# A change to a kernel

A Trainium2 kernel in raw Bass. Each change is traced through the code before it is run; then its result is given, and at the end why.

## The inputs

From the reference program:

~~~python
D_MODEL = 1024
BATCH = 1
SEQ = 256
DEPTH = 2
HEAD_DIM = 64
POOL_WIDTH = D_MODEL // 4
POOL_WINDOWS = (2, 4, 8, 16)
N_POOL_GROUPS = len(POOL_WINDOWS)
POOL_GC = POOL_WIDTH // N_POOL_GROUPS
ATTN_WIDTH = D_MODEL - POOL_WIDTH
N_ATTN_HEADS = ATTN_WIDTH // HEAD_DIM
DIL_PATTERNS = ((128, 1), (512, 4), (2048, 16))
HEADS_PER_PATTERN = N_ATTN_HEADS // len(DIL_PATTERNS)
ROT_DIM = HEAD_DIM // 4
ROPE_THETA = 500000.0
BLK = 128
D_FF = 4 * D_MODEL
PLE_DIM = 256
EPS = 1e-6
DEPTH_2 = 1
GRID_W = 64
CTX_LEN = 256
DN_HEADS = 4
DN_DK = 128
DN_DV = 128
DN_KEY = DN_HEADS * DN_DK
DN_VAL = DN_HEADS * DN_DV
DN_CONV = 3
CHUNK = 64
SC_WIDTH = 512
SC_CONV = 3
FN_GROUPS = 4
FN_GROUP_DIM = 128
FN_WIDTH = FN_GROUPS * FN_GROUP_DIM
N_BRANCH = 3
D_FF_2 = ((8 * D_MODEL // 3 + 255) // 256) * 256
IN_SIZES = (2 * DN_KEY + DN_VAL, DN_VAL, 4 * DN_HEADS, 3 * SC_WIDTH, FN_WIDTH)
N_IN = 2 * DN_KEY + DN_VAL + DN_VAL + 4 * DN_HEADS + 3 * SC_WIDTH + FN_WIDTH
def setup_inputs(seed=0):
    out = dict(first_inputs(seed))
    for name, value in second_inputs(seed + 1).items():
        if name != "x":
            out[name + "_2"] = value
    return out
def setup_inputs(seed=0):
    import zlib
    import numpy as np
    out = dict(_drawn_inputs(seed))
    spreads = {}
    factors = {'norm1': 4.89,
     'pool_scale': 5.317,
     'norm3': 200.0,
     'ctx_2': 34.408,
     'c_ctx_2': 52.512,
     'norm1_g_2': 6.743,
     'dn_onorm_g_2': 178.795,
     'b_gate_2': 8.0,
     'norm2_g_2': 64.0,
     'final_g_2': 28.112,
     'norm2': 7.203,
     'dn_a_log_2': 3.393,
     'dn_dt_bias_2': 3.375,
     'w_fn_out_2': 3.956}
    for name, (base, spread) in spreads.items():
        noise = np.random.default_rng([zlib.crc32(name.encode()), seed]).standard_normal(out[name].shape)
        drawn = base * np.exp(spread * noise) if base else spread * noise
        out[name] = jnp.asarray(drawn.astype(out[name].dtype))
    for name, factor in factors.items():
        out[name] = (out[name] * factor).astype(out[name].dtype)
    return out
~~~

## The kernel

This version passes the check below. Parts that the changes do not touch are left out, as marked.

~~~python
from contextlib import ExitStack
import numpy as np
import concourse.bass as bass
from concourse import mybir
F32 = mybir.dt.float32
F32R = mybir.dt.float32r
I32 = mybir.dt.int32
ALU = mybir.AluOpType
ACT = mybir.ActivationFunctionType
AX = mybir.AxisListType
P = 128
T = 256
TT = T // P
D = 1024
KT = D // P
DEPTH = 2
HEAD = 64
GROUPS = ((128, 1), (512, 4), (2048, 16))
HPG = 4
POOL_WINDOWS = (2, 4, 8, 16)
ROT = HEAD // 4
# ... lines 22 to 29 left out
QSCALE = HEAD ** -0.5
# ... lines 31 to 44 left out
LATE_MODS = 8
ROPE_MOVES = 16 * 4
def const_columns():
    at, out = 0, {}
# ... lines 49 to 58 left out
def const_tables():
# ... lines 60 to 68 left out
    half = ROT // 2
# ... lines 70 to 115 left out
    out, at = {}, DEPTH * LV
# ... lines 117 to 125 left out
FILL = {"ctx": dict(ba=1, norm=2, tok=1, T0=1, T1=1, T2=1, T3=1, P=1, x0=1, u1=1, u3=1, s0=1,
# ... lines 127 to 130 left out
LAT_EXTRA = {"P": [("mod", 16)], "x0": [("mod", 17), ("modr", 8)], "z1": [("modc", 8)],
             "z2": [("mod", 18)], "x2": [("mod", 19), ("modr", 9)], "t2": [("modc", 9)],
             "z3": [("mod", 20)], "x3": [("mod", 21), ("modr", 10)], "t3": [("modc", 10)],
             "z4": [("mod", 22)], "x4": [("mod", 23), ("modr", 11)], "t4": [("modc", 11)]}
# ... lines 135 to 140 left out
        self.full, self.free = full, free
# ... lines 142 to 155 left out
    def bank(self, name):
        return self.uses[name]
# ... lines 158 to 166 left out
def filler(part, step, between=None):
    left = dict(FILL[part])
    def fill(point, most=None):
        for entry in LAT_EXTRA.get(point, []) if between else []:
            between(*entry)
# ... lines 172 to 177 left out
def heads(b):
    return [HPG * g + 2 * b + i for g in range(3) for i in range(2)]
HEADS = heads(0) + heads(1)
CTX_LAYER = 1
# ... lines 182 to 208 stand in the diff
V_ORDER = [x for k, x in ATT[0] if k == "V"]
CAT_ORDER = [2 + x if k == "V" else 0 for k, x in ATT[0] if k in ("V", "pool")]
def up_at(j):
    return 14 + j if j < 2 else 13 + 2 * j
# ... lines 213 to 215 left out
class Stream:
    def __init__(self):
        self.chunks, self.at, self.split, self.direct = [], {}, {}, {}
    def add(self, name, src, n=CH, direct=False):
        self.at[name] = len(self.chunks)
        kind = self.direct if direct else self.split
        kind[name] = len(kind)
        self.chunks.append((name, src, n))
# ... lines 224 to 227 left out
    def piece(self, name, half):
        return (2 * self.split[name] + half) % PIECES
    def pieces(self, name, half=0):
        return 2 * self.split[name] + half + 1
# ... lines 232 to 235 left out
def two_blocks(nc, a, out):
    K, NK = const_columns()
    V, ROWS_A, NV = vec_columns()
    with ExitStack() as ctx:
        def sb(name, shape, dt=F32):
            return ctx.enter_context(nc.sbuf_tensor(name, shape, dt))
        sems = {}
        def S(name):
            if name not in sems:
                sems[name] = ctx.enter_context(nc.semaphore(name))
            return sems[name]
# ... lines 247 to 263 left out
        modc = sb("mod_cols", [P, 48, 2])
# ... lines 265 to 270 left out
        rstd_w = sb("rstd", [P, T + 4])
# ... lines 272 to 277 left out
        in_hi = [yhi[:, k, :] for k in range(4)] + all_hi[4:]
        in_lo = [ylo[:, k, :] for k in range(4)] + all_lo[4:]
        class Arena:
            def __init__(self, at=0):
                self.at = at
            def __call__(self, *shape):
# ... lines 284 to 289 left out
                elif len(shape) == 3:
# ... lines 291 to 321 left out
        banks = Banks([S(f"bank_full{b}") for b in range(8)], [S(f"bank_free{b}") for b in range(8)])
        block = ctx.enter_context(nc.Block())
        def k_all(w, c, n=256):
            return w[:, c:c + n].rearrange("(k p) n -> p k n", p=P)
# ... lines 326 to 330 left out
        ctx_src = [k_all(w_in2, c) for c in (K2, K2 + 256, V2, V2 + 256)]
        def layer_src(layer):
            w_in, w_out = a["w_in"][layer], a["w_out"][layer]
            w_up, w_down = a["w_up"][layer], a["w_down"][layer]
            src = []
# ... lines 336 to 342 stand in the diff
            src += up[0:2]
            for j in range(UPS):
                src += [down[j]] + up[j + 2:j + 3]
            src += [k_all(a["w_ple"][layer], 512 * c, 512) for c in range(2)]
            src += [k_all(a["w_gate"][layer], 256 * c) for c in range(4)]
            assert len(src) == LAYER_CHUNKS
            return src
        post_src = [k_all(w_in2, c) for c in (0, 256, K2, K2 + 256, V2, V2 + 256, Z2, Z2 + 256)]
        post_src += [k_all(w_in2, c + e) for c in (SB2, SC2, SX2, FN2) for e in (0, 256)]
        for b, name in ((2, "w_fn_out_2"), (1, "w_sc_out_2"), (0, "w_dn_out_2")):
            post_src += [k_all(a["w_gate_2"][0], D * b + 256 * c) for c in range(4)]
            post_src += [k_all(a[name][0], 512 * c, 512) for c in range(2)]
        post_src += [k_all(a["w_o_2"][0], 256 * c) for c in range(4)]
        ffn = []
        for j in range(FF2 // 256):
            ffn += [k_all(a["w_ffn_in_2"][0], 256 * j), k_all(a["w_ffn_in_2"][0], FF2 + 256 * j)]
# ... lines 359 to 363 left out
        def add_direct(entries):
            for kind, x in entries:
                if kind in ("mod", "ctx"):
# ... lines 367 to 374 stand in the diff
                if s == 11:
                    add_direct(direct[early:])
                st.add((layer, s), src[s], CH // 2 if s in (46, 47) else CH)
                add_direct(FFN_EXTRA[layer].get(s - 1, []))
        for layer in range(DEPTH):
            layer_stream(layer)
        for l, src in enumerate(post_src):
            st.add(("post", l), src)
            if l == LAST_FILL:
                add_direct(LAT_MODS)
        def chunk(layer, s):
            if s < LAYER_CHUNKS:
                return layer, s
            return (layer + 1, s - LAYER_CHUNKS) if layer + 1 < DEPTH else ("post", s - LAYER_CHUNKS)
        def split_hi(act, name, halves=(0, 1)):
            n = st.width(name)
            for half in halves:
                slot = st.piece(name, half)
                if half == 0:
                    act.wait_ge(landed[st.slot(name)], st.loads(name))
                v = st.pieces(name, half) - PIECES
                if v > 0:
                    act.wait_ge(pieces_done, v)
                nc.scalar.activation(whi[:, slot, 0:n], raw[:, st.slot(name), n * half:n * (half + 1)],
                                     ACT.Copy).then_inc(hi_ready, 1)
        def split_lo(dve, name, halves=(0, 1)):
            n = st.width(name)
            for half in halves:
                slot = st.piece(name, half)
                dve.wait_ge(hi_ready, st.pieces(name, half))
                nc.vector.tensor_tensor(wlo[:, slot, 0:n], raw[:, st.slot(name), n * half:n * (half + 1)],
                                        whi[:, slot, 0:n].bitcast(F32), ALU.subtract).then_inc(lo_ready, 1)
# ... lines 407 to 414 left out
        def project(pe, name, out_tile, kts, act_hi, act_lo, wait_act=None, first=True, last=True):
            n = st.width(name)
            kp = max(kts // 2, 1)
            ms = n // kp // P
            for half in range(2):
                slot = st.piece(name, half)
                pe.wait_ge(lo_ready, st.pieces(name, half))
                for m in range(ms):
                    bank, c = out_tile(m)
                    o = ps[bank][:, c:c + T]
                    for k in range(kp):
                        f = half * kp + k
                        if wait_act and m == 0:
                            wait_act(f)
                        at = k * ms * P + m * P
                        mm = three(pe, o, whi[:, slot, at:at + P], wlo[:, slot, at:at + P],
                                   act_hi[f], act_lo[f],
                                   start=first and half == 0 and k == 0 and c == 0,
                                   stop=last and half == 1 and k == kp - 1)
                mm.then_inc(pieces_done, 1)
        def project_rows(pe, name, first_bank, hi, lo, first, last, half_way):
            for half in range(2):
                slot = st.piece(name, half)
                pe.wait_ge(lo_ready, st.pieces(name, half))
                for n in range(2):
                    w = slice(512 * n, 512 * (n + 1))
                    for t in range(TT):
                        tok = slice(P * t, P * (t + 1))
                        mm = three(pe, ps[first_bank + 2 * n + t][:, :], hi[half][:, tok], lo[half][:, tok],
                                   whi[:, slot, w], wlo[:, slot, w], start=first and half == 0,
                                   stop=last and half == 1)
                    if last and half == 1 and n == 0:
# ... lines 447 to 456 left out
        def project_whole(pe, name, bank, act):
            pe.wait_ge(landed[st.slot(name)], st.loads(name))
            for m in range(2):
                for k in range(KT):
                    at = 256 * k + P * m
# ... lines 462 to 469 stand in the diff
                    o = ps[bank][:, T * t:T * (t + 1)]
                    for k in range(4):
                        f = 4 * half + k
                        mm = three(pe, o, in_hi[f][:, P * t:P * (t + 1)], in_lo[f][:, P * t:P * (t + 1)],
                                   whi[:, slot, 256 * k:256 * (k + 1)], wlo[:, slot, 256 * k:256 * (k + 1)],
                                   start=half == 0 and k == 0 and t == 0, stop=half == 1 and k == 3)
                mm.then_inc(pieces_done, 1)
        def wide(v, n):
            return v.unsqueeze(1).broadcast_to([P, n, T])
# ... lines 479 to 484 left out
        def pair(b):
            return ps[b][:, :].rearrange("p (m t) -> p m t", m=2)
# ... lines 487 to 565 left out
        def pe_delta(pe, part, d_, take, fill):
            lat = part == "lat"
            told = lambda name, n: (S("dn_" + name), n + (CTX_TOLD[name] if lat else 0))
            C = lambda use: banks.claim(pe, f"{part}_{use}", take())
# ... lines 570 to 1012 left out
        L = Arena()
# ... lines 1014 to 1024 left out
        mx, sm, nb, dm, ex, wl, fac = (stat[:, i, :].rearrange("p (g b i q) -> p g b i q", g=3, b=2, i=2)
# ... lines 1026 to 1029 left out
        PADW = 16
        win = [L(2, PADW + T) for _ in range(5)]
# ... lines 1032 to 1047 left out
        early = Arena(after_tables)
# ... lines 1049 to 1079 left out
        def _(pe):
            full = banks.filled
            tr = lambda o, x: nc.tensor.transpose(o, x, ident)
            def mod_columns(j):
                b = banks.bank(f"mod{j}")
                pe.wait_ge(S("mod_copied"), j + 1)
                for i in range(4):
                    mm = tr(ps[b][:, P * i:P * (i + 1)], rows_of(j)[:, P * i:P * (i + 1)])
                full(mm, b)
            def mod_chunk(i, take):
                j, r = i // 2, i % 2
                if r == 0:
                    banks.claim(pe, f"mod{j}", take())
                b = banks.bank(f"mod{j}")
                name = ("mod", i)
                if i == 0:
                    pe.wait_ge(S("small_tables"), 1)
                pe.wait_ge(landed[st.slot(name)], st.loads(name))
                for k in range(4):
                    mm = nc.tensor.matmul(ps[b][32 * k:32 * (k + 1), :], mod_cond[:, 4 * r + k, :],
                                          raw[:, st.slot(name), 512 * k:512 * (k + 1)], start=r == 0, stop=r == 1,
                                          skip_group_check=True)
                mm.then_inc(direct_done, 1)
# ... lines 1103 to 1110 left out
            def features_first(pair_names, src, arrived):
                for c in range(4):
                    arrived(c)
                    b = pair_names(c)
                    for i in range(2):
                        for t in range(TT):
                            at = P * (2 * c + i)
                            mm = tr(ps[b][:, T * i + P * t:T * i + P * (t + 1)], src[:, t, at:at + P])
# ... lines 1119 to 1132 left out
            for layer in range(DEPTH):
                W = lambda use: banks.wait_full(pe, (layer, use))
                low, high = ring([0, 1, 2, 3]), ring([4, 5, 6, 7] if layer else [6, 7, 4, 5])
                CL = lambda use: banks.claim(pe, (layer, use), low())
                C = lambda use: banks.claim(pe, (layer, use), high())
# ... lines 1138 to 1147 left out
                def scores(n):
                    for hd in HEADS[4 * n:4 * n + 4]:
                        wait("qk_ready", 2 * (hd // HPG) + 2, 6)
                        b = CL(f"s{hd}")
                        lo, m = HEAD * (hd % 2), hd // 2
                        qh, kh = q_r[lo:lo + HEAD, m, :], k_r[lo:lo + HEAD, m, :]
                        nc.tensor.matmul(ps[b][:, 0:P], qh[:, 0:P], kh[:, 0:P], start=True, stop=True)
                        full(nc.tensor.matmul(ps[b][:, P:P + T], qh[:, P:T], kh, start=True, stop=True), b)
                for s in range(6):
                    b = C(f"qk{s}")
                    project(pe, (layer, s), lambda m: (b, T * m), KT, in_hi, in_lo,
                            (lambda f: wait("n1_act", f + 1, KT)) if s == 0 else None)
                    if s == 0:
                        wait("side_landed", 16 * 3, 16 * 3)
                        b = CL("p")
                        for k in range(2):
                            for t in range(TT):
                                mm = tr(ps[b][:, T * k + P * t:T * k + P * (t + 1)], p_tok[:, t, P * k:P * (k + 1)])
                        full(mm, b)
                    elif s == 1:
                        ssq("ssq1", 1, CL("ssq1"))
# ... lines 1169 to 1188 stand in the diff
                        full(tr(ps[b][:, 2 * P:3 * P], e[:, 2 * P:3 * P]), b)
                    elif kind == "V":
                        n = V_ORDER.index(x)
                        wait("probT_ready", 2 * n + 2, 12)
                        wait("v_ready", x // 2 + 1, 3)
                        b = CL(f"pv{x}")
                        for i in range(2):
                            hd = 2 * x + i
                            pt = probT[:, T_ORDER.index(hd) % 4, :]
                            vh = v_t[:, :, HEAD * hd:HEAD * (hd + 1)]
                            o = ps[b][HEAD * i:HEAD * (i + 1), :]
                            nc.tensor.matmul(o[:, 0:T], vh[:, 0, :], pt[:, 0:T], start=True, stop=False,
                                             skip_group_check=True)
# ... lines 1202 to 1211 stand in the diff
                        for i in range(2):
# ... lines 1213 to 1222 stand in the diff
                        project_whole(pe, ("ctx", x), banks.claim(pe, f"ctx_c{x}", high()), hc)
                    elif kind == "ba":
                        ctx_beta_alpha(low)
                def cat_ready(f):
# ... lines 1227 to 1229 left out
                def step():
                    s = todo.pop(0)
                    kind, j = KIND.get(s, ("out", s - 10))
                    if kind == "out":
                        b = C(f"out{j}")
                        project(pe, (layer, s), lambda m: (b, T * m), KT, all_hi, all_lo,
                                cat_ready if j == 0 else None)
                    elif kind == "up":
                        b = C(f"up{j}")
                        project(pe, (layer, s), lambda m: (b, T * m), KT, all_hi, all_lo,
                                (lambda f: wait("n2_act", f + 1, KT)) if j == 0 else None)
                        if j == SSQ2_AT:
                            ssq("ssq2", 2, C("ssq2"))
# ... lines 1243 to 1249 left out
                    for kind, x in FFN_EXTRA[layer].get(s, []):
                        if kind == "mod":
                            mod_chunk(x, high)
                        elif kind == "modc":
                            mod_columns(x)
                if layer == CTX_LAYER:
                    pe_delta(pe, "ctx", D_CTX, high, filler("ctx", step))
# ... lines 1257 to 1259 left out
                for c in range(2):
                    for i in range(2):
                        banks.claim(pe, (layer, f"ple{2 * c + i}"), 4 + 2 * c + i)
                    project(pe, (layer, 46 + c), lambda m: (4 + 2 * c + m // 2, T * (m % 2)), 2, tiles(phi, 0, 2), tiles(plo, 0, 2))
# ... lines 1264 to 1267 left out
                for c in range(4):
# ... lines 1269 to 1271 left out
                    project(pe, (layer, 48 + c), lambda m: (b, T * m), KT, all_hi, all_lo,
                            (lambda f: wait("n3_act", f + 1, KT)) if c == 0 else None)
            take = ring(range(8))
            C = lambda use: banks.claim(pe, use, take())
            def sum_tiles(b, src, signal, before, per):
                for k in range(KT):
                    if k % per == 0:
                        pe.wait_ge(S(signal), before + k // per + 1)
                    mm = nc.tensor.matmul(ps[b][:, 0:T], ones, src[:, k, :], start=k == 0, stop=k == KT - 1)
# ... lines 1281 to 1350 left out
            high = ring([4, 5, 6, 7])
# ... lines 1352 to 1367 left out
            for half in range(2):
                for t in range(TT):
                    c = 2 * half + t
                    pe.wait_ge(S("y_cols"), 4 * (half + 1))
# ... lines 1372 to 1376 left out
        def _(act):
            full = lambda use: banks.wait_full(act, use)
            free = lambda ins, b: ins.then_inc(banks.free[b], 1)
            def mod_copy(j):
                act.wait_ge(direct_done, st.direct["mod", 2 * j + 1] + 1)
                nc.scalar.activation(rows_of(j), ps[banks.bank(f"mod{j}")][:, :], ACT.Copy).then_inc(S("mod_copied"), 1)
# ... lines 1383 to 1413 left out
            act.dma_start(w_ba[:, :, :], k_all(w_in2, BA2, 16)).then_inc(S("w_ba_landed"), 16)
# ... lines 1415 to 1422 left out
            for layer in range(DEPTH):
# ... lines 1424 to 1426 left out
                done = lambda s: act.wait_ge(pieces_done, st.pieces((layer, s), 1))
# ... lines 1428 to 1449 left out
                if layer:
                    split_hi(act, chunk(layer, 1))
                if layer == CTX_LAYER:
# ... lines 1453 to 1455 left out
                nc.scalar.activation(phi[:, :, :], pair(b), ACT.Copy).then_inc(S("p_hi"), 1)
                for s in range(6):
                    if s:
                        split_hi(act, chunk(layer, s + 1))
                    done(s)
                    if s == 1:
# ... lines 1462 to 1465 left out
                        free(nc.scalar.activation(rstd_w[:, :], ps[b][:, 0:T + 4], ACT.Ln, scale=1.0 / D, bias=eps_col), b)
                        act.drain()
                        nc.scalar.activation(rstd_w[:, :], rstd_w[:, :], ACT.Exp, scale=-0.5).then_inc(S("rstd_1"), 1)
# ... lines 1469 to 1471 left out
                    if layer == CTX_LAYER:
                        ctx_rows(s)
                    free(nc.scalar.activation(z_raw[s % 2], pair(bank(f"qk{s}")), ACT.Copy), bank(f"qk{s}"))
                    act.drain().then_inc(S("z_raw"), 1)
                if layer == CTX_LAYER:
                    for c in range(4):
                        b = W(f"ctx{c}")
# ... lines 1479 to 1481 left out
                        for m in range(2):
                            k = 2 * c + m
                            ins = nc.scalar.activation(hc[:, k, :], ps[b][:, T * m:T * (m + 1)], ACT.Identity,
                                                       scale=gains[:, 1, k:k + 1], bias=modc[:, k, 1:2])
# ... lines 1486 to 1492 stand in the diff
                                                   ACT.Copy, scale=rstd_w[:, T + 2 * t:T + 2 * t + 1])
                    free(ins, b)
                    act.drain().then_inc(S("v_ready"), 1)
# ... lines 1496 to 1502 stand in the diff
                            nc.scalar.activation(e, e, ACT.Exp, scale=QSCALE, bias=nb[:, g, batch, i, t:t + 1],
                                                 accum_out=sm[:, g, batch, i, t:t + 1])
                        if n % 6 == 5:
                            wait("top_ready", batch + 1, 2)
# ... lines 1507 to 1520 stand in the diff
                        if i >= 4:
                            W(f"pv{V_ORDER[(i - 4) // 2]}")
# ... lines 1523 to 1538 stand in the diff
                            at = layer * LV + 24 + i
# ... lines 1540 to 1554 stand in the diff
                    nc.scalar.activation(kv, kv, ACT.Silu).then_inc(S("silu"), 1)
                    ln_exp_tables()
                todo = list(range(10, 46))
                def step():
                    s = todo.pop(0)
                    kind, j = KIND.get(s, ("out", s - 10))
                    if kind == "out":
                        if j < 3:
                            split_hi(act, chunk(layer, 12 + j))
                        else:
                            done(13)
                            norm_hi("n2", KT, lambda k: wait("h2_ready", k // 2 + 1, 4) if k % 2 == 0 else None)
                        return
                    split_hi(act, chunk(layer, s + 1))
                    if kind == "up":
                        done(s)
                        b = bank(f"up{j}")
                        free(nc.scalar.activation(relu[j % 2], pair(b), ACT.Relu), b)
# ... lines 1573 to 1583 left out
                    for kind, x in FFN_EXTRA[layer].get(s, []):
                        if kind == "modr":
                            mod_copy(x)
                if layer == CTX_LAYER:
                    act_delta(act, "ctx", D_CTX, filler("ctx", step))
                while todo:
                    step()
                split_hi(act, chunk(layer, 47))
                wait("inv_ms", 1, 1)
                for n in range(2):
                    if n == 0:
                        wait("down_half", 1, 1)
                    else:
                        done(45)
                    free(nc.scalar.activation(down_rows[2 * n], ps[2 * n][:, :], ACT.Copy, scale=inv_ms[:, 0:1]), 2 * n)
                    act.drain().then_inc(S("down_act"), 1)
                split_hi(act, chunk(layer, 48))
                for c in range(4):
                    norm_hi("n3", 2 * KT, lambda k: wait("h3_ready", k // 2 + 1, 4) if k % 2 == 0 else None,
                            range(2 * c, 2 * c + 2))
                    if c == 1:
                        split_hi(act, chunk(layer, 49))
                square_tiles()
                def next_input(c):
                    if layer + 1 < DEPTH:
                        if c == 2:
                            done(51)
                        norm_hi("n1", LV, lambda k: wait("h1_ready", k // 2 + 1, 4) if k % 2 == 0 else None,
                                range(2 * c, 2 * c + 2), in_hi)
# ... lines 1613 to 1629 left out
            done = lambda l: act.wait_ge(pieces_done, st.pieces(("post", l), 1))
            nxt = lambda l: split_hi(act, ("post", l + 1)) if ("post", l + 1) in st.split else None
            rms(W("norm1"), T, 1.0 / D, rstd[:, :], bias=col("eps2")).then_inc(S("post_rstd"), 1)
            for k in range(KT):
                act.wait_ge(S("mt"), k + 1)
                nc.scalar.activation(xhi[:, k, :], mt[:, k, :], ACT.Identity,
                                     bias=modc[:, k, 0:1]).then_inc(S("mt_hi"), 1)
# ... lines 1637 to 1691 left out
            for c in range(2):
                b = W(f"fpos{c}")
                nc.scalar.activation(yhi[:, 2 * c:2 * c + 2, :], pair(b), ACT.Copy).then_inc(S("branch_hi"), 1)
            for n, br in enumerate((2, 1, 0)):
                for c in range(4):
# ... lines 1697 to 1708 left out
                    if n and c == 0:
                        src = (sc_y, o_n)[n - 1]
# ... lines 1711 to 1726 left out
            for k in range(KT):
                act.wait_ge(S("mt"), KT + k + 1)
                nc.scalar.activation(xhi[:, k, :], mt[:, k, :], ACT.Identity,
                                     bias=modc[:, 24 + k, 0:1]).then_inc(S("mt_hi"), 1)
# ... lines 1731 to 1767 left out
        def _(dve):
# ... lines 1769 to 1804 left out
            def mod_sum(j):
                b = full(f"mod{j}")
                bm = vec[:, V["b_mod_2"] + 4 * j:V["b_mod_2"] + 4 * j + 4].unsqueeze(2).broadcast_to([P, 4, 2])
                parts = ps[b][:, :].rearrange("p (m k j) -> p m j k", m=4, k=4)[:, :, 0:2, :]
                free(v.tensor_reduce(modc[:, 4 * j:4 * j + 4, :], parts, AX.X, ALU.add), b)
                dve.drain()
                v.tensor_tensor(modc[:, 4 * j:4 * j + 4, :], modc[:, 4 * j:4 * j + 4, :], bm, ALU.add)
                if j == 3:
                    dve.drain()
                    gain_of(0, "norm1_g_2", 8, 0)
                    gain_of(1, "norm1_g_2", 8, 1)
                    dve.drain().then_inc(S("mod_early"), 1)
                if j == 9:
                    dve.drain()
                    gain_of(2, "norm2_g_2", 32, 0)
                if j == 3:
                    fn = vec[:, V["final_norm"]:V["final_norm"] + KT]
                    v.tensor_tensor(final_g[:, 0, :], fn, gains[:, 0, :], ALU.mult)
                    v.tensor_tensor(final_g[:, 1, :], fn, fn, ALU.mult)
                    dve.drain()
                    v.tensor_scalar(final_g[:, 1, :], final_g[:, 1, :], EPS, None, ALU.add)
# ... lines 1826 to 1835 left out
            for k in range(KT):
# ... lines 1837 to 1839 left out
                v.scalar_tensor_tensor(in_lo[k], ps[b][:, T * (k % 2):T * (k % 2 + 1)], vec[:, k:k + 1],
                                       in_hi[k].bitcast(F32), ALU.mult, ALU.subtract).then_inc(S("n1_act"), 1)
                if k == 3:
                    split_lo(dve, (0, 0), (0,))
            split_lo(dve, (0, 0), (1,))
            for layer in range(DEPTH):
# ... lines 1846 to 1848 left out
                done = lambda s: dve.wait_ge(pieces_done, st.pieces((layer, s), 1))
# ... lines 1850 to 1863 left out
                split_lo(dve, chunk(layer, 1))
# ... lines 1865 to 1867 left out
                free(v.tensor_tensor(plo[:, :, :], pair(b), phi[:, :, :].bitcast(F32), ALU.subtract), b)
                dve.drain().then_inc(S("p_act"), 1)
                def rotated(s):
                    dve.wait_ge(S(f"z_turned{s % 2}"), ROPE_MOVES * (layer * 3 + s // 2 + 1))
                    v.tensor_tensor(z_sin[s % 2], z_sin[s % 2], wide(tab_s, 2), ALU.mult)
                    dve.drain()
                    wait("z_cos", s + 1, 6)
                    dst = (k_r, q_r)[s % 2][:, 2 * (s // 2):2 * (s // 2) + 2, :]
                    v.tensor_tensor(dst, z_sin[s % 2], z_cos[s % 2], ALU.add).then_inc(S("qk_ready"), 1)
                def maxima(first, last):
                    for n in range(first, last):
                        hd = HEADS[n]
                        b = W(f"s{hd}")
                        g, batch, i = hd // HPG, n // 6, hd % 2
                        mask = col("mask", 384 * g, 384)
                        v.tensor_tensor(prob[:, hd, 0:P], ps[b][:, 0:P], mask[:, 0:P], ALU.add)
                        ins = v.tensor_tensor_reduce(prob[:, hd, P:384], ps[b][:, P:384], mask[:, P:384], 1.0, -3e38,
                                                     ALU.add, ALU.max, mx[:, g, batch, i, 1:2])
# ... lines 1886 to 1894 stand in the diff
                    flat = lambda x, g: x[:, g, batch].rearrange("p i q -> p (i q)")
                    v.tensor_tensor(top[:, batch], flat(mx, 0), flat(mx, 1), ALU.max)
                    dve.drain()
                    v.tensor_tensor(top[:, batch], top[:, batch], flat(mx, 2), ALU.max)
                    dve.drain()
                    for g in range(3):
                        v.tensor_tensor(flat(dm, g), flat(mx, g), top[:, batch], ALU.subtract)
                    dve.drain().then_inc(S("top_ready"), 1)
                def weights(batch):
                    flat = lambda x, g: x[:, g, batch].rearrange("p i q -> p (i q)")
                    wait("exp_ready", batch + 1, 2)
                    for g in range(3):
                        v.tensor_tensor(flat(wl, g), flat(ex, g), flat(sm, g), ALU.mult)
                    dve.drain()
                    v.tensor_tensor(tot[:, batch], flat(wl, 0), flat(wl, 1), ALU.add)
                    dve.drain()
                    v.tensor_tensor(tot[:, batch], tot[:, batch], flat(wl, 2), ALU.add)
                    dve.drain()
                    v.reciprocal(rtot[:, batch], tot[:, batch])
                    dve.drain()
                    for g in range(3):
                        v.tensor_tensor(flat(fac, g), flat(ex, g), rtot[:, batch], ALU.mult)
                    dve.drain()
                    for hd in heads(batch):
                        g, i = hd // HPG, hd % 2
                        for t in range(TT):
                            e = prob[:, hd, P * t:P * t + P * (t + 1)]
                            ins = v.tensor_scalar(e, e, fac[:, g, batch, i, t:t + 1], None, ALU.mult)
                        ins.then_inc(S("prob_ready"), 1)
                for s in range(1, 6):
                    split_lo(dve, chunk(layer, s + 1))
                    if s == 1:
# ... lines 1927 to 1931 left out
                            dve.wait_ge(S("small_tables"), 1)
                            v.tensor_scalar(neg_a[:, :], neg_a[:, :], -1.0, None, ALU.mult)
                        v.tensor_tensor(tab_c, rope_c[:, :], rstd_w[:, 0:T], ALU.mult)
# ... lines 1935 to 1960 stand in the diff
                        conv_sides(dve, D_CTX.sil, b, 4 + 2 * x, T).then_inc(banks.free[b], 1)
# ... lines 1962 to 1971 stand in the diff
                        b = bank(f"pv{x}")
                        free(v.tensor_tensor(xlo[:, 2 + x, :], ps[b][:, 0:T], xhi[:, 2 + x, :].bitcast(F32),
                                             ALU.subtract), b)
                    else:
                        b = bank("pool")
                        for i in range(2):
                            ins = v.scalar_tensor_tensor(xlo[:, i, :], ps[b][:, T * i:T * (i + 1)], gain(24 + i),
                                                         xhi[:, i, :].bitcast(F32), ALU.mult, ALU.subtract)
# ... lines 1980 to 1988 stand in the diff
                    kind, j = KIND.get(s, ("out", s - 10))
                    if kind == "out":
                        if j:
                            split_lo(dve, chunk(layer, 11 + j))
                        done(s)
                        b = bank(f"out{j}")
                        hc_ = h[:, 2 * j:2 * j + 2, :]
                        free(v.tensor_tensor(hc_, hc_, pair(b), ALU.add), b)
# ... lines 1997 to 2000 left out
                    split_lo(dve, chunk(layer, s + 1))
# ... lines 2002 to 2010 left out
                    for kind, x in FFN_EXTRA[layer].get(s, []):
                        if kind == "modc":
                            mod_sum(x)
                if layer == CTX_LAYER:
                    dve_delta(dve, "ctx", D_CTX, filler("ctx", step))
                while todo:
                    step()
                split_lo(dve, chunk(layer, 47))
                wait("inv_ms", 1, 1)
                for n in range(2):
                    if n == 0:
                        wait("down_half", 1, 1)
                    else:
                        done(45)
# ... lines 2025 to 2027 left out
                for c in range(4):
                    b = W(f"h3{c}")
                    hc_ = h[:, 2 * c:2 * c + 2, :]
                    free(v.tensor_tensor(hc_, hc_, pair(b), ALU.add), b)
                    dve.drain().then_inc(S("h3_ready"), 1)
                    if c == 1:
                        split_lo(dve, chunk(layer, 48))
# ... lines 2035 to 2037 left out
                split_lo(dve, chunk(layer, 49))
                wait("rstd_3", 1, 1)
                def gate_in(c):
                    done(48 + c)
                    b = bank(f"gate{c}")
                    free(v.tensor_tensor(update[c], pair(b), wide(rstd[:, :], 2), ALU.mult), b)
# ... lines 2044 to 2067 left out
            done = lambda l: dve.wait_ge(pieces_done, st.pieces(("post", l), 1))
# ... lines 2069 to 2132 left out
            for n in range(3):
                for c in range(4):
                    nxt(l)
                    if n and c == 0:
                        src = (sc_y, o_n)[n - 1]
# ... lines 2138 to 2213 left out
        def _(pool):
# ... lines 2215 to 2222 left out
            for layer in range(DEPTH):
                pool.wait_ge(S("tab_ready"), layer + 1)
                for s in range(6):
# ... lines 2226 to 2228 left out
                    g.tensor_tensor(z_cos[s % 2], z_raw[s % 2], wide(tab_c, 2), ALU.mult).then_inc(S("z_cos"), 1)
                pool.wait_ge(S("tables"), 16)
                pool.wait_ge(S("u_ready"), layer + 1)
# ... lines 2232 to 2249 left out
        def _(sp):
            def slot_free(n):
# ... lines 2252 to 2256 left out
                else:
                    sp.wait_ge(direct_done, st.direct[before] + 1)
            def load(n):
                name, src, size = st.chunks[n]
                slot_free(n)
                dst = raw[:, n % RAW, 0:size].rearrange("p (k n) -> p k n", k=src.shape[1])
                sp.dma_start(dst, src).then_inc(landed[n % RAW], 16)
# ... lines 2264 to 2266 left out
            def turn_halves(layer, s):
# ... lines 2268 to 2270 left out
                half = ROT // 2
                for i in range(2):
                    for to, of in ((0, half), (half, 0)):
                        to, of = HEAD * i + to, HEAD * i + of
                        sp.dma_start(z_sin[s % 2][to:to + half], z_raw[s % 2][of:of + half]).then_inc(
# ... lines 2276 to 2314 left out
~~~

## The check

Each version is built for the chip and then run in the instruction-level simulator with its race detector on. The run must end, and the outputs must be finite and agree with the reference within bounds. A version can fail by a data race, a semaphore race, a deadlock, NaN or inf, wrong values, a read of memory that it has not written, or a refusal by the build. The simulator fills memory that was never written with NaN and refuses most reads of bytes that still belong to an earlier tile.

## Change 1, to the kernel above

~~~diff
--- before.py
+++ after.py
@@ -182,27 +182,25 @@
 def attention_order(layer):
     pairs = [(b, g) for b in range(2) for g in range(3)]
     extra = ATT_EXTRA[layer]
-    out = [("v2", 0)]
+    out = []
     for i, (b, g) in enumerate(pairs):
         out += [("T", HPG * g + 2 * b), ("T", HPG * g + 2 * b + 1)]
-        if i == 0:
-            out.append(("v2", 1))
-        else:
+        if i:
             out.append(("V", 2 * pairs[i - 1][1] + pairs[i - 1][0]))
-        if i == 5:
+        if i == 3:
             out.append(("pool", 0))
         out += extra.get(i, [])
     return out + [("V", 2 * g + b)] + extra.get("V", [])
 def mod(*chunks):
     return [("mod", i) for i in chunks]
 ATT_EXTRA = (
-    {1: mod(0, 1), 2: [("modr", 0)] + mod(2, 3), 3: [("modc", 0)], 4: [("modr", 1)], 5: [("modc", 1)]},
+    {},
     {1: [("ctx", 0)], 2: [("ctx", 1)], 3: [("conv", 0), ("ctx", 2)], 4: [("conv", 1), ("ctx", 3)], 5: [("conv", 2)],
      "V": [("conv", 3), ("ba", 0)]})
 FFN_EXTRA = ({}, {})
-for j in range(2, LATE_MODS):
+for j in range(LATE_MODS):
     for at, entry in ((0, ("mod", 2 * j)), (1, ("mod", 2 * j + 1)), (1, ("modr", j)), (2, ("modc", j))):
-        FFN_EXTRA[0].setdefault(15 + 3 * (j - 2) + at, []).append(entry)
+        FFN_EXTRA[0].setdefault(15 + 3 * j + at, []).append(entry)
 LAT_MODS = mod(*range(2 * LATE_MODS, 2 * MOD_PAIRS))
 ATT = [attention_order(layer) for layer in range(DEPTH)]
 T_ORDER = [x for k, x in ATT[0] if k == "T"]
@@ -336,7 +334,7 @@
             for g in range(3):
                 src += [k_all(w_in, 256 + 768 + 256 * g), k_all(w_in, 256 + 256 * g)]
             v0, v1, v2 = (k_all(w_in, 256 + 1536 + 256 * g) for g in range(3))
-            src += [v0, v1, k_all(w_in, 0), v2]
+            src += [k_all(w_in, 0), v0, v1, v2]
             src += [k_all(w_out, 256 * c) for c in range(4)]
             up = [k_all(w_up, 256 * j) for j in range(UPS)]
             down = [k_rows(w_down, 256 * j) for j in range(UPS)]
@@ -367,8 +365,8 @@
                     st.add((kind, x), (mod_src if kind == "mod" else ctx_src)[x], direct=True)
         def layer_stream(layer):
             src = layer_src(layer)
-            direct = [e for e in ATT[layer] if e[0] in ("mod", "ctx")]
-            early = 4 if layer == 0 else 3
+            direct = [e for e in ATT[layer] if e[0] == "ctx"]
+            early = 3
             for s in range(LAYER_CHUNKS):
                 if s == 10:
                     add_direct(direct[:early])
@@ -462,8 +460,8 @@
                     mm = nc.tensor.matmul(ps[bank][:, T * m:T * (m + 1)], raw[:, st.slot(name), at:at + P], act[:, k, :],
                                           start=k == 0, stop=k == KT - 1)
             mm.then_inc(direct_done, 1)
-        def project_tokens(pe, name, bank, halves=(0, 1)):
-            for half in halves:
+        def project_tokens(pe, name, bank):
+            for half in range(2):
                 slot = st.piece(name, half)
                 pe.wait_ge(lo_ready, st.pieces(name, half))
                 for t in range(TT):
@@ -1169,20 +1167,25 @@
                     if s == 4 and layer == CTX_LAYER:
                         features_first(lambda c: CL(f"ctx{c}"), in_tok,
                                        lambda c: pe.wait_ge(S("ctx_scaled"), 1) if c == 0 else None)
+                if layer != CTX_LAYER:
+                    scores(0)
+                b = C("u")
+                project(pe, (layer, 6), lambda m: (b, T * m), KT, in_hi, in_lo)
+                scores(0 if layer == CTX_LAYER else 1)
                 b = C("v0")
-                project_tokens(pe, (layer, 6), b)
-                scores(0)
+                project_tokens(pe, (layer, 7), b)
+                scores(1 if layer == CTX_LAYER else 2)
                 b = C("v1")
-                project_tokens(pe, (layer, 7), b)
-                scores(1)
-                b = C("u")
-                project(pe, (layer, 8), lambda m: (b, T * m), KT, in_hi, in_lo)
-                scores(2)
+                project_tokens(pe, (layer, 8), b)
+                if layer == CTX_LAYER:
+                    scores(2)
+                b = C("v2")
+                project_tokens(pe, (layer, 9), b)
                 for kind, x in ATT[layer]:
                     if kind == "T":
                         i = T_ORDER.index(x)
                         wait("prob_ready", i + 1, 12)
-                        b = C(f"pT{x}") if i < 2 else CL(f"pT{x}")
+                        b = CL(f"pT{x}") if layer == CTX_LAYER else C(f"pT{x}")
                         e = prob[:, x, :]
                         tr(ps[b][:, 0:P], e[:, 0:P])
                         tr(ps[b][:, P:2 * P], e[:, P:2 * P])
@@ -1202,10 +1205,6 @@
                             mm = nc.tensor.matmul(o[:, P:T], vh[:, 1, :], pt[:, T:T + P], start=False, stop=True,
                                                   skip_group_check=True)
                         full(mm, b)
-                    elif kind == "v2":
-                        if x == 0:
-                            C("v2")
-                        project_tokens(pe, (layer, 9), banks.bank((layer, "v2")), (x,))
                     elif kind == "pool":
                         wait("pool_y", 1, 1)
                         b = CL("pool")
@@ -1213,10 +1212,6 @@
                             mm = nc.tensor.matmul(ps[b][:, T * i:T * (i + 1)], pool_w[:, i, :],
                                                   win[0][:, i, PADW:], start=True, stop=True)
                         full(mm, b)
-                    elif kind == "mod":
-                        mod_chunk(x, high)
-                    elif kind == "modc":
-                        mod_columns(x)
                     elif kind == "ctx":
                         if x == 0:
                             pe.wait_ge(S("hc_ready"), 4)
@@ -1486,7 +1481,7 @@
                         free(ins, b)
                         act.drain().then_inc(S("hc_ready"), 1)
                 def values(c):
-                    done((6, 7, 9)[c])
+                    done(7 + c)
                     b = bank(f"v{c}")
                     for t in range(TT):
                         ins = nc.scalar.activation(v_t[:, t, 256 * c:256 * (c + 1)], ps[b][:, T * t:T * (t + 1)],
@@ -1496,7 +1491,8 @@
                 def exps(first, last):
                     for n in range(first, last):
                         hd = HEADS[n]
-                        wait("max_ready", n + 1, 12)
+                        if n % 2 == 0:
+                            wait("max_ready", n // 2 + 1, 6)
                         g, batch, i = hd // HPG, n // 6, hd % 2
                         for t in range(TT):
                             e = prob[:, hd, P * t:P * t + P * (t + 1)]
@@ -1507,14 +1503,15 @@
                             nc.scalar.activation(ex[:, :, batch], dm[:, :, batch], ACT.Exp, scale=QSCALE)
                             act.drain().then_inc(S("exp_ready"), 1)
                 split_hi(act, chunk(layer, 7))
+                split_hi(act, chunk(layer, 8))
+                exps(0, 6)
                 values(0)
-                split_hi(act, chunk(layer, 8))
-                exps(0, 4)
+                split_hi(act, chunk(layer, 9))
+                exps(6, 8)
                 values(1)
-                split_hi(act, chunk(layer, 9))
-                exps(4, 8)
-                if layer == CTX_LAYER:
-                    split_hi(act, chunk(layer, 10))
+                split_hi(act, chunk(layer, 10))
+                exps(8, 12)
+                values(2)
                 for kind, x in ATT[layer]:
                     if kind == "T":
                         i = T_ORDER.index(x)
@@ -1523,16 +1520,11 @@
                         b = W(f"pT{x}")
                         free(nc.scalar.activation(probT[:, i % 4, :], ps[b][:, 0:384], ACT.Copy), b)
                         act.drain().then_inc(S("probT_ready"), 1)
-                        if layer != CTX_LAYER and i == 9:
-                            split_hi(act, chunk(layer, 10), (0,))
-                        if layer == CTX_LAYER and i == 5:
+                        if i == (9 if layer == CTX_LAYER else 5):
                             split_hi(act, chunk(layer, 11))
                     elif kind == "V":
                         b = W(f"pv{x}")
                         nc.scalar.activation(xhi[:, 2 + x, :], ps[b][:, 0:T], ACT.Copy).then_inc(S("cat_hi"), 1)
-                    elif kind == "v2" and x == 1:
-                        exps(8, 12)
-                        values(2)
                     elif kind == "pool":
                         b = W("pool")
                         for i in range(2):
@@ -1540,15 +1532,10 @@
                             ins = nc.scalar.activation(xhi[:, i, :], ps[b][:, T * i:T * (i + 1)], ACT.Copy,
                                                        scale=vec[:, at:at + 1])
                         ins.then_inc(S("cat_hi"), 1)
-                    elif kind == "modr":
-                        mod_copy(x)
                     elif kind == "conv":
                         act.wait_ge(direct_done, st.direct["ctx", x] + 1)
                         b = banks.bank(f"ctx_c{x}")
                         conv_middle(D_CTX.sil, b, 4 + 2 * x).then_inc(S("conv1"), 1)
-                if layer != CTX_LAYER:
-                    split_hi(act, chunk(layer, 10), (1,))
-                    split_hi(act, chunk(layer, 11))
                 if layer == CTX_LAYER:
                     act.wait_ge(S("conv"), 4)
                     kv = D_CTX.sil[:, 4:12, :]
@@ -1886,9 +1873,10 @@
                         dve.drain()
                         v.tensor_reduce(mx[:, g, batch, i, 0:1], prob[:, hd, 0:P], AX.X, ALU.max)
                         free(ins, b)
-                        dve.drain()
-                        v.tensor_scalar(nb[:, g, batch, i, :], mx[:, g, batch, i, :], -QSCALE, None,
-                                        ALU.mult).then_inc(S("max_ready"), 1)
+                        if i == 1:
+                            dve.drain()
+                            v.tensor_scalar(nb[:, g, batch], mx[:, g, batch], -QSCALE, None,
+                                            ALU.mult).then_inc(S("max_ready"), 1)
                         if n % 6 == 5:
                             greatest(batch)
                 def greatest(batch):
@@ -1935,26 +1923,35 @@
                         v.tensor_tensor(tab_s, rope_s[:, :], rstd_w[:, 0:T], ALU.mult)
                         dve.drain().then_inc(S("tab_ready"), 1)
                     rotated(s - 1)
-                split_lo(dve, chunk(layer, 7))
-                rotated(5)
-                split_lo(dve, chunk(layer, 8))
+                def windows():
+                    done(6)
+                    b = bank("u")
+                    free(v.tensor_tensor(win[0][:, :, PADW:], pair(b), wide(rstd_w[:, 0:T], 2), ALU.mult), b)
+                    dve.drain().then_inc(S("u_ready"), 1)
                 dve.wait_ge(S("tables"), 16)
-                maxima(0, 4)
-                split_lo(dve, chunk(layer, 9))
-                maxima(4, 8)
-                weights(0)
+                if layer == CTX_LAYER:
+                    split_lo(dve, chunk(layer, 7))
+                    rotated(5)
+                    windows()
+                    maxima(0, 4)
+                    split_lo(dve, chunk(layer, 8))
+                    maxima(4, 8)
+                    split_lo(dve, chunk(layer, 9))
+                    weights(0)
+                else:
+                    maxima(0, 4)
+                    split_lo(dve, chunk(layer, 7))
+                    windows()
+                    rotated(5)
+                    maxima(4, 8)
+                    split_lo(dve, chunk(layer, 8))
+                    weights(0)
+                    split_lo(dve, chunk(layer, 9))
                 maxima(8, 12)
-                done(8)
-                b = bank("u")
-                free(v.tensor_tensor(win[0][:, :, PADW:], pair(b), wide(rstd_w[:, 0:T], 2), ALU.mult), b)
-                dve.drain().then_inc(S("u_ready"), 1)
                 weights(1)
-                if layer == CTX_LAYER:
-                    split_lo(dve, chunk(layer, 10))
+                split_lo(dve, chunk(layer, 10))
                 n = 0
                 for kind, x in ATT[layer]:
-                    if kind == "modc":
-                        mod_sum(x)
                     if kind == "conv":
                         b = banks.bank(f"ctx_c{x}")
                         dve.wait_ge(S("conv1"), x + 1)
@@ -1962,10 +1959,8 @@
                         dve.drain().then_inc(S("conv"), 1)
                     if kind not in ("V", "pool"):
                         continue
-                    if n == 3 and layer == CTX_LAYER:
+                    if n == (5 if layer == CTX_LAYER else 3):
                         split_lo(dve, chunk(layer, 11))
-                    if n == 5 and layer != CTX_LAYER:
-                        split_lo(dve, chunk(layer, 10), (0,))
                     n += 1
                     wait("cat_hi", n, 7)
                     if kind == "V":
@@ -1980,9 +1975,6 @@
                         free(ins, b)
                     dve.drain().then_inc(S("cat_act"), 1)
                 dve.drain().then_inc(S("side_free"), 1)
-                if layer != CTX_LAYER:
-                    split_lo(dve, chunk(layer, 10), (1,))
-                    split_lo(dve, chunk(layer, 11))
                 todo = list(range(10, 46))
                 def step():
                     s = todo.pop(0)
~~~

### Trace

**Step 1. The diff in order.**
- `attention_order`: the `v2` entries go and `pool` moves from pair 5 to pair 3. All six layer-0 `ATT_EXTRA` mod entries go.
- `FFN_EXTRA[0]`: j runs over 0..7, at steps 15+3j to 17+3j.
- `layer_src`: chunk 6 is u, and 7, 8, 9 are v0, v1, v2.
- `layer_stream`: direct entries are ctx only, with `early = 3`.
- `project_tokens`: both halves always run.
- PE: u, v0, v1, v2 and scores are reordered; pT uses the high ring in layer 0 and the low ring in layer 1.
- ACT: `values` waits on 7+c, `max_ready` is waited per pair, and splits and exps are reordered.
- DVE: `nb` is written per pair; `windows()` is new; split, maxima and weights order changes by layer.

**Step 2. Chunk numbers against users.** PE projects 6 into u and 7, 8, 9 into v0..v2. ACT uses `done(7 + c)`, and DVE `windows` uses `done(6)` with `bank("u")`. All four sources are 256 columns wide. The printed users agree.

**Step 3. max_ready.** `HEADS` is 0,1,4,5,8,9,2,3,6,7,10,11. i==1 falls at n=1,3,5,7,9,11, giving six increments per layer. ACT waits 1 at n=0, 3 at n=4 and 6 at n=10, always with period 6. Is `mx` for i=0 complete when `nb[:, g, batch]` is computed? At n=1 the `dve.drain()` under `if i == 1` follows both reduces. The i=0 `prob` writes also precede it. `greatest` at n=5 and n=11 comes after that drain. Operands are [P,2,2] on both sides. Closed.

**Step 4. Layer 0 low banks.** The low ring is 0,1,2,3: p 0, ssq1 1, s0 2, s1 3, s4 0, s5 1. p and ssq1 are freed during the s loop. `scores(0)` needs `qk_ready` 4, which `rotated(3)` supplies. So `scores(0)` before u does not need `rotated(5)`. `scores(1)` (8,9,2,3) needs `qk_ready` 6 and banks 2,3,0,1, freed by `maxima(0, 4)`.

**Step 5. Layer 0 cycle check.** DVE: `maxima(0, 4)`, lo 7, `windows` (chunk 6 done), `rotated(5)`, `maxima(4, 8)`, lo 8, `weights(0)`, lo 9, `maxima(8, 12)`, `weights(1)`, lo 10. Lo 6 was made in the s=5 trip, so PE can finish u after `scores(0)`. DVE then passes `windows`, `rotated(5)` releases `scores(1)`, and `maxima(4, 8)` proceeds.
ACT: hi 7, hi 8, `exps(0, 6)` needing max_ready 3 and top_ready 1, both from `maxima(4, 8)`. That phase waits on nothing later in ACT. `weights(0)` then has exp_ready 1. `values(0)` needs chunk 7, whose lo is early. Hi 9 follows, then `exps(6, 8)` with count 4. `values(1)` needs chunk 8, whose lo precedes `weights(0)`. `exps(8, 12)` needs `maxima(8, 12)`, fed by `scores(2)`, which PE issues before v1. `values(2)` needs chunk 9, lo 9 being before those maxima.

**Step 6. The split ring.** PIECES is left out. Could hi 8 or hi 10 wait on a piece PE reaches too late? Even with only two piece slots, hi 8 needs chunk 7, reached after `scores(1)`, for which ACT is not needed. Hi 10 needs chunk 9 at worst. PE runs it once lo 9 exists, and DVE makes lo 9 after `weights(0)`. No cycle at any such size.

**Step 7. High banks.** Layer 0 ring 6,7,4,5: qk0..5 take 6,7,4,5,6,7; u 4, v0 5, v1 6, v2 7. The first four pT take 4,5,6,7, freed by `windows` and `values(0..2)`, all ahead of the T loop. pT number five waits on ACT's copy of the first. Layer 1 ring 4,5,6,7: u 6, v0 7, v1 4, v2 5, then ctx_c0..3 at 6,7,4,5. Each is freed before ACT enters the loop.

**Step 8. Layer 1.** DVE: lo 7, `rotated(5)`, `windows`, `maxima(0, 4)`, lo 8, `maxima(4, 8)`, lo 9, `weights(0)`. PE: u, scores 0, v0, scores 1, v1, scores 2, v2. Low ring: p 0, ssq1 1, ctx0..3 at 2,3,0,1, then s0 2. ACT's `hc` copies free ctx before `split_hi 7`. `maxima(4, 8)` needs v0 (lo 7, early) and `scores(1)`. All advance.
Hi 10 needs its load, behind ctx 0..2. RAW is left out. The passing version waited for hi 10 before ACT's attention loop, hence before ctx 0 could be consumed, so at least four slots exist; with four the load needs only lo 9. ACT has already given hi 9, so lo 9 comes.

**Step 9. Chunk 11.** Layer 1: ACT splits at T number 9, and DVE takes lo at n=5, before the sixth cat entry. By T number 9 PE has passed ctx 0..2, which frees any slot chunk 11 or ctx 3 could need. Layer 0: ACT at T number 5, DVE at n=3 (pool entry). ACT reaches T number 5 earlier than pool. DVE has freed earlier pv banks, so neither queue blocks the other.

**Step 10. probT and cat.** T number 4 reuses probT slot 0 after `W(pv V_ORDER[0])`; PE issues that V after T number 3. `V_ORDER` and `CAT_ORDER` are derived from the new list, and ACT and DVE walk the same list. ACT writes `xhi[:, 2 + x, :]`, which overlaps `in_hi[4:]`. v2's whole projection now precedes every V in PE, and the Trainium skill's TensorE page says matmuls complete in program order, so `W(pv)` covers those reads.

**Step 11. pool.** u_ready comes earlier in DVE, `pool_y` follows on the Pool engine, and PE waits for it at pair 3. Nothing in Pool's printed waits depends on later attention work: tab_ready, tables, u_ready. In layer 0 `windows` precedes `rotated(5)`; Pool's sixth z_cos needs z_raw and tab_c, and nothing from `windows` or `rotated(5)`. The win allocations follow in one arena; their overlap with other buffers is in lines left out.

**Step 12. tables.** DVE now waits `tables` before lo 7, where it used to wait after lo 8. If SP queued that DMA behind a load needing lo 7, it would hang. The issuing line is left out, so this remains a risk, not a finding.

**Step 13. mods.** j=0 uses chunks at steps 15 and 16, row copy at 16, columns at 17; j=7 ends at 38, inside 10..45. `add_direct(FFN_EXTRA[layer].get(s - 1, []))` puts them in stream in the same order as their use. `mod_copied` j+1 counts from 1 with j=0 first. Each bank is held for three steps, with fewer than four other high claims between. `mod_sum(3)` at step 26 still precedes layer 1's `hc` use of gains. The i==0 `small_tables` wait stays. `rows_of` is left out.

**Step 14. Weighing.** No printed line gives a fault. The riskiest new access is DVE's pair-wide `nb` from `mx`, closed by the drain under `if i == 1`; next is v2's activations against `xhi`, closed by `W(pv)`. Remaining doubt sits in the table load's place and in buffer overlaps. The forecast is that the version passes.

Verdict before the run: it passes the check (chance of passing: 77 in 100).

### Result

The version passed the check. It also gave the right result on a Trainium2 chip.

## Why change 1 passed

A near version deadlocked:

~~~text
DeadlockException: Deadlock detected!
simulate(): machine quiescent with 15 timeline(s) still parked — deadlock:
  Core 0: ACT waits for PE, PE waits for ACT.
  Core 0: ACT is stuck at I-10002 (Activation, kernel.py:1559): pieces_done (Sem106) is 30 and must be >= 32. PE I-1071 (Matmult, kernel.py:410) would add 1, but comes 28 instructions after I-1042, where PE is stuck; 319 more instructions would add to it.
  Core 0: PE is stuck at I-1042 (Matmult, kernel.py:1080): mod_copied (Sem140) is 0 and must be >= 1. ACT I-10013 (Activation, kernel.py:1377) would add 1, but comes 7 instructions after I-10002, where ACT is stuck; 10 more instructions would add to it.
[cut]
~~~

From that version to this one:

~~~diff
--- before.py
+++ after.py
@@ -201,5 +201,5 @@
 for j in range(LATE_MODS):
     for at, entry in ((0, ("mod", 2 * j)), (1, ("mod", 2 * j + 1)), (1, ("modr", j)), (2, ("modc", j))):
-        FFN_EXTRA[0].setdefault(12 + 3 * j + at, []).append(entry)
+        FFN_EXTRA[0].setdefault(15 + 3 * j + at, []).append(entry)
 LAT_MODS = mod(*range(2 * LATE_MODS, 2 * MOD_PAIRS))
 ATT = [attention_order(layer) for layer in range(DEPTH)]
@@ -1186,5 +1186,5 @@
                         i = T_ORDER.index(x)
                         wait("prob_ready", i + 1, 12)
-                        b = C(f"pT{x}")
+                        b = CL(f"pT{x}") if layer == CTX_LAYER else C(f"pT{x}")
                         e = prob[:, x, :]
                         tr(ps[b][:, 0:P], e[:, 0:P])
~~~

The weak place is the new schedule of the first modulation rows in layer 0. ACT's `step()` runs `FFN_EXTRA` entries only past its `out` branch, which ends in `return`, so entries at steps 10 to 13 are dropped. The PE `step()` shows no such return in its printed `out` branch. With `15 + 3 * j + at`, the earliest entry is at step 15. `("modr", 0)` is at 16 and `("modc", 0)` at 17, so ACT copies row 0 before PE's `mod_columns(0)` needs it.

The near version used 12. `("modr", 0)` fell on step 13, an `out` step, and ACT never issued `mod_copy(0)`. PE then waited in `mod_columns(0)` at step 14 for `mod_copied` >= 1, found at 0. ACT waited at step 15, `done(15)`, which is 2*15+2 = 32, while `pieces_done` was 30, the end of chunk 14.

The message agrees: I-10013 plus "10 more instructions" makes 11 increments, one short of the 12 copies j = 0..11. The first one left is j = 1, at step 16. The deciding rule comes from the code, and the message confirms it. The `pT` ring line differs only for layer 1, which the stall does not reach.

The trace in hindsight. The outcome was reached without the deciding line. Step 13 came nearest but tested only "inside 10..45"; the near version's steps 12 to 35 lie inside that range too. ACT needs 14 or later because of `return`.

Step 1 says "All six layer-0 `ATT_EXTRA` mod entries"; there are eight: four `mod`, two `modr`, two `modc`. The other numbers recount correctly.

Steps 11, 12 and 13 left doubts on unprinted lines (arena overlap, the table load, `rows_of`). The pass shows no fault there in the checked run. Step 6 bounded PIECES instead of guessing, and step 8 inferred the RAW size. Step 14 ranked `nb` first, but the dropped copy was the nearer risk.

To carry over. When work is attached to numbered steps that several engines walk, check each engine's step function for an early `return` at the new step number. A signal skipped on one engine leaves another waiting.
